# A change to a kernel

A Trainium2 kernel in raw Bass. Each change is traced through the code before it is run; then its result is given, and at the end why.

## The inputs

From the reference program:

~~~python
D_MODEL = 1024
BATCH = 1
SEQ = 512
DEPTH = 2
D_FF = 2816
HEAD_DIM = 64
DA_HEADS = 4
DA_QK = 32
MLA_HEADS = 6
MLA_Q_RANK = 256
MLA_KV_RANK = 128
MLA_NOPE = 64
MLA_ROPE = 32
ROPE_THETA = 10000.0
NSA_HEADS = 6
NSA_KV_HEADS = 2
NSA_GROUP = NSA_HEADS // NSA_KV_HEADS
NSA_CMP_LEN = 32
NSA_CMP_STRIDE = 16
NSA_CMP_HIDDEN = 128
NSA_SLC_LEN = 64
NSA_TOPN = 16
NSA_WINDOW = 512
FORCE_BONUS = 100.0
Q_BLOCK = 128
SLC_Q_BLOCK = 64
NEG_INF = -1e30
RMS_EPS = 1e-6
MIX_WIDTH = (DA_HEADS + MLA_HEADS + NSA_HEADS) * HEAD_DIM
IN_SPLITS = (
    DA_HEADS * 2 * DA_QK,
    DA_HEADS * 2 * DA_QK,
    DA_HEADS * HEAD_DIM,
    MLA_Q_RANK,
    MLA_KV_RANK,
    MLA_ROPE,
    NSA_HEADS * HEAD_DIM,
    NSA_KV_HEADS * HEAD_DIM,
    NSA_KV_HEADS * HEAD_DIM,
    NSA_KV_HEADS * HEAD_DIM,
    NSA_KV_HEADS * HEAD_DIM,
    NSA_KV_HEADS * HEAD_DIM,
    NSA_KV_HEADS * HEAD_DIM,
    3 * NSA_HEADS,
)
D_IN = sum(IN_SPLITS)
_drawn_inputs = setup_inputs
def setup_inputs(seed: int = 0) -> dict:
    key = jax.random.key(seed)
    k = jax.random.split(key, 24)
    def nrm(kk, shape, scale):
        return jax.random.normal(kk, shape, jnp.float32) * scale
    D, F, L = D_MODEL, D_FF, DEPTH
    return {
        "x": nrm(k[0], (BATCH, SEQ, D), 1.0),
        "c": nrm(k[1], (BATCH, D), 1.0),
        "ada_w": nrm(k[2], (L, D, 9 * D), 0.5 * D ** -0.5),
        "ada_b": nrm(k[3], (L, 9 * D), 0.02),
        "norm_ffn1": 1.0 + nrm(k[4], (L, D), 0.01),
        "norm_mix": 1.0 + nrm(k[5], (L, D), 0.01),
        "norm_ffn2": 1.0 + nrm(k[6], (L, D), 0.01),
        "ffn1_w_in": nrm(k[7], (L, D, 2 * F), D ** -0.5),
        "ffn1_w_out": nrm(k[8], (L, F, D), F ** -0.5),
        "ffn2_w_in": nrm(k[9], (L, D, 2 * F), D ** -0.5),
        "ffn2_w_out": nrm(k[10], (L, F, D), F ** -0.5),
        "w_in": nrm(k[11], (L, D, D_IN), D ** -0.5),
        "w_out": nrm(k[12], (L, MIX_WIDTH, D), MIX_WIDTH ** -0.5),
        "da_lambda": nrm(k[13], (L, 4, DA_QK), 0.1),
        "da_subln": 1.0 + nrm(k[14], (L, 2 * DA_QK), 0.01),
        "mla_q_norm": 1.0 + nrm(k[15], (L, MLA_Q_RANK), 0.01),
        "mla_kv_norm": 1.0 + nrm(k[16], (L, MLA_KV_RANK), 0.01),
        "mla_w_uq": nrm(k[17], (L, MLA_Q_RANK, MLA_HEADS * (MLA_NOPE + MLA_ROPE)), MLA_Q_RANK ** -0.5),
        "mla_w_ukv": nrm(k[18], (L, MLA_KV_RANK, MLA_HEADS * (MLA_NOPE + HEAD_DIM)), MLA_KV_RANK ** -0.5),
        "nsa_cmp_pos": nrm(k[19], (L, 2, NSA_CMP_LEN, HEAD_DIM), 0.1),
        "nsa_cmp_w1": nrm(k[20], (L, 2, NSA_CMP_LEN * HEAD_DIM, NSA_CMP_HIDDEN), (NSA_CMP_LEN * HEAD_DIM) ** -0.5),
        "nsa_cmp_w2": nrm(k[21], (L, 2, NSA_CMP_HIDDEN, HEAD_DIM), NSA_CMP_HIDDEN ** -0.5),
        "final_norm": 1.0 + nrm(k[22], (D,), 0.01),
    }
def setup_inputs(seed=0):
    import zlib
    import numpy as np
    out = dict(_drawn_inputs(seed))
    spreads = {}
    factors = {'norm_ffn1': 8.0,
     'norm_mix': 8.0,
     'norm_ffn2': 8.0,
     'da_lambda': 25.524,
     'da_subln': 64.0,
     'mla_q_norm': 8.0,
     'mla_kv_norm': 8.0,
     'nsa_cmp_pos': 6.064,
     'final_norm': 31.521}
    for name, (base, spread) in spreads.items():
        noise = np.random.default_rng([zlib.crc32(name.encode()), seed]).standard_normal(out[name].shape)
        drawn = base * np.exp(spread * noise) if base else spread * noise
        out[name] = __import__('jax').numpy.asarray(drawn.astype(out[name].dtype))
    for name, factor in factors.items():
        out[name] = (out[name] * factor).astype(out[name].dtype)
    return out
~~~

## The kernel

This version passes the check below. Parts that the changes do not touch are left out, as marked.

~~~python
from contextlib import ExitStack
import concourse.bass as bass
from concourse import mybir
F32 = mybir.dt.float32
F32R = mybir.dt.float32r
BF16 = mybir.dt.bfloat16
ACT = mybir.ActivationFunctionType
ALU = mybir.AluOpType
AX = mybir.AxisListType
P = 128
D = 1024
T = 512
L = 2
F = 2816
KT = D // P
FT = F // P
QT = T // P
EPS = 1e-6
BIG = -1e30
ADDS = 5
FLT_MAX = 3.4028234663852886e38
SUB = 64.0
CLAMP = 2e19
DA_H, DA_QK, MLA_H, NSA_H, HD = 4, 32, 6, 6, 64
# ... lines 25 to 30 stand in the diff
FFN_UNITS = FFN_IN + FFN_OUT
MIX_IN, MIX_UP, MIX_OUT = 19, 3, KT
MIX0 = FFN_UNITS
FFN2_0 = MIX0 + MIX_IN + MIX_UP + MIX_OUT
UNITS = FFN2_0 + FFN_UNITS
assert UNITS % RAW == 0 and UNITS % SPLIT == 0
SLOT = OUT_BLOCKS * P
PC = 3
NM = 9 * KT
PIECES = NM // PC
FIRST = 6
AT_START = 3
ADA_AT = {2: 0, 3: 1, 5: 2, 6: 3}
IN_PIECES = 12
CHUNK = PC * P
IN_TILES = ["cq0", "cq1", "ckv", "krg", "aq0", "aq1", "ak0", "ak1", "av0", "av1",
            "nq0", "kc", "vc", "nq1", "nq2", "ks", "kw", "vs", "vw"]
UP0 = 10
UNIT_OF = {n: (i if i < UP0 else i + MIX_UP) for i, n in enumerate(IN_TILES)}
# ... lines 50 to 62 left out
BANK = {n: b for n, b, _ in JOBS}
# ... lines 64 to 76 left out
        self.steps = [(h, i, b) for h in range(heads) for i in range(QT) for b in range(branches)]
# ... lines 78 to 86 left out
def build(nc, a, out):
    with ExitStack() as ctx:
        place = [0]
        where = {}
# ... lines 91 to 98 left out
        place[0] = 16512
        def sb(name, shape, dt=F32):
            t = at(name, place[0], shape, dt)
            place[0] = where[name][1]
            return t
        def sem(name):
            return ctx.enter_context(nc.semaphore(name))
        x = sb("x_res", [P, KT, T])
        h_hi = sb("h_hi", [P, KT, T], F32R)
        h_lo = sb("h_lo", [P, KT, T], F32R)
        raw = [sb(f"raw{i}", [P, SLOT]) for i in range(RAW)]
        w_hi = [sb(f"w_hi{i}", [P, SLOT], F32R) for i in range(SPLIT)]
        w_lo = [sb(f"w_lo{i}", [P, SLOT], F32R) for i in range(SPLIT)]
        ada_raw = sb("ada_raw", [P, KT, CHUNK])
        ada_acc = sb("ada_acc", [P, CHUNK])
        wa = [sb(f"wa{i}", [P, T]) for i in range(2)]
        wb = [sb(f"wb{i}", [P, T]) for i in range(2)]
        ssq = sb("ssq", [P, T])
        diag = sb("diag", [P, QT, P])
        ident = sb("ident", [P, P])
        ones = sb("ones", [P, P])
# ... lines 120 to 124 left out
        mods = sb("mods", [P, NM])
        ada_bias = sb("ada_bias", [P, L * NM + FIRST * PC])
        cond = sb("cond", [P, KT])
        craw = sb("craw", [P, KT])
        gains = sb("gains", [P, L, 3, KT])
# ... lines 130 to 132 left out
        lsum = sb("lsum", [P, L, 2])
        lexp = sb("lexp", [P, L, 2])
# ... lines 135 to 139 left out
        scale_n = sb("scale_n", [P, KT])
        gate_n = sb("gate_n", [P, KT])
        rms4 = sb("rms4", [P, QT])
        rin4 = sb("rin4", [P, QT])
# ... lines 144 to 153 left out
        place[0] = arena
        mix = sb("mix", [P, KT, T])
# ... lines 156 to 158 left out
        probT = [sb(f"probT{i}", [P, QT, P]) for i in range(3)]
        lat_hi = at("lat_hi", where["probT0"][0], [P, 3, T], F32R)
        lat_lo = at("lat_lo", where["mix"][0] + 3 * T * 4, [P, 3, T], F32R)
        mvt = [mix[:, 6, :], mix[:, 7, :]]
        avt = [wb[1][:, :], diag[:, :, :].rearrange("p i q -> p (i q)")]
# ... lines 164 to 169 stand in the diff
        mk = sb("mk", [96, MLA_H, T])
        mv = sb("mv", [P, QT, MLA_H * HD])
        rt1 = wa[0]
        rt2 = wa[1]
        aq = sb("aq", [P, DA_H, T])
        ak = sb("ak", [P, DA_H, T])
        av = sb("av", [P, QT, DA_H * HD])
        ao = sb("ao", [P, 2, T])
        assert place[0] <= limit, place[0] - limit
        place[0] = group
# ... lines 180 to 192 stand in the diff
        vpad = sb("vpad", [96, 2, 3 * HD])
        sce = sb("sce", [P, NSA_H, NCP])
        scp = sb("scp", [P, 2, NSA_H, NCP])
        sc6 = sb("sc6", [P, 4, NSA_H])
        assert place[0] <= limit, place[0] - limit
        bank = [ctx.enter_context(nc.psum_tensor(f"bank{i}", [P, T], F32)) for i in range(8)]
        gate_bank, up_bank = [bank[0], bank[2]], [bank[1], bank[3]]
# ... lines 200 to 211 stand in the diff
        lo_ready = sem("lo_ready")
        unit_done = sem("unit_done")
# ... lines 214 to 217 left out
        acc_step = sem("acc_step")
        colsum_done = sem("colsum_done")
        mods_ready = sem("mods_ready")
        resid_ready = sem("resid_ready")
        sq_ready = sem("sq_ready")
        ssq_ready = sem("ssq_ready")
        stat_ready = sem("stat_ready")
        rms_ready = sem("rms_ready")
        rin_ready = sem("rin_ready")
        diag_ready = sem("diag_ready")
# ... lines 228 to 233 stand in the diff
        setup_a = sem("setup_a")
        job_done = sem("job_done")
# ... lines 236 to 247 left out
        sqb = [wa[0], wa[1], wb[0]]
# ... lines 249 to 260 left out
        mix_ready = sem("mix_ready")
        pool_ready = sem("pool_ready")
        passed = sem("passed")
        out_ready = sem("out_ready")
        out_written = sem("out_written")
        NCONST = 13
        RA, RV = reads(JOBS[-1][0], "A"), reads(JOBS[-1][0], "V")
        block = ctx.enter_context(nc.Block())
        def settled(eng):
# ... lines 270 to 283 stand in the diff
                sp.wait_ge(lo_ready, l * UNITS + u + 1)
                sp.dma_start(raw[u0 % RAW][:, 0:width],
                             src[bass.ds(l * n_src + v, 1), :, :].rearrange("o p c -> p (o c)")
                             ).then_inc(raw_landed[u0 % RAW], 16)
            def stream(l, u0, src, n_src, width, v0=0):
# ... lines 289 to 305 left out
            for k in range(KT):
                sp.wait_ge(out_ready, k + 1)
                sp.dma_start(out[:, k, :], mix[:, k, :]).then_inc(out_written, 16)
            sp.wait_ge(out_written, 16 * KT)
        @block.gpsimd
        def _(pool):
            pool.memset(ones[:, :], 1.0).then_inc(pool_ready, 1)
            pool.memset(eps[:, :], EPS).then_inc(pool_ready, 1)
            pool.memset(eps_sub[:, :], EPS / SUB ** 2).then_inc(pool_ready, 1)
            pool.memset(rms4[:, :], 0.0).then_inc(unit_done, SPLIT)
            pool.memset(rin4[:, :], 0.0).then_inc(lo_ready, RAW)
            pool.memset(diag[:, 0, :], 0.0).then_inc(resid_ready, 3)
            def ada(n):
                pool.wait_ge(acc_step, n * KT + AT_START * KT)
                pool.dma_start(ada_raw[:, :, :], a["ada_w"][bass.ds(n + FIRST, 1), :, :, :].rearrange(
# ... lines 321 to 334 stand in the diff
                with pool.Fori(0, IN_PIECES + 1) as j:
                    ada(l * PIECES + j)
                squares(l * 3 + 1, l * PIECES + IN_PIECES + 1)
                pool.wait_ge(unit_done, l * UNITS + MIX0 + SPLIT)
                settled(pool)
                for r in (0, HD):
                    pool.dma_start(aq[r + DA_QK:r + DA_QK + 2, :, :], a["da_q_rows"]).then_inc(rows_landed, 16)
# ... lines 342 to 348 stand in the diff
                    pool.dma_start(dst, a[src][bass.ds(l, 1), :, :, :].rearrange("o p a b -> p (o a) b")
                                   ).then_inc(nrows_landed, 16)
                for dst, src in [(nq[HD:HD + 2, :, :], a["nsa_q_rows"]),
                                 (nk[HD:HD + 2, :, :, :].rearrange("p a b t -> p (a b) t"), a["nsa_k_rows"]),
                                 (kcmp[HD:HD + 2, :, :], a["cmp_k_rows"])]:
                    pool.dma_start(dst, src).then_inc(nrows_landed, 16)
# ... lines 355 to 359 left out
        def _(pe):
            def block3(dst, slot, b, r_hi, r_lo, first, last, cols=P):
                hi = w_hi[slot][:, b * P:b * P + cols]
                lo = w_lo[slot][:, b * P:b * P + cols]
                pe.matmul(dst, hi, r_hi, start=first, stop=False)
                pe.matmul(dst, hi, r_lo, start=False, stop=False)
                return pe.matmul(dst, lo, r_hi, start=False, stop=last)
            def unit_wait(l, u, j=0):
                pe.wait_ge(lo_ready, l * UNITS + j + u + 1 + RAW)
            def column_sums(steps):
                pe.wait_ge(acc_step, steps)
                for c in range(PC):
                    mm = pe.matmul(ada_bank[:, c:c + 1], ada_acc[:, c * P:(c + 1) * P], ones[:, 0:1],
# ... lines 373 to 395 stand in the diff
                    for n, banks in ((0, gate_bank), (1, up_bank)):
                        u = base + 2 * f + n
                        unit_wait(l, u, it * 2)
                        if n == 0 and f >= 2:
                            pe.wait_ge(prod_ready, (l * 2 + q) * FT + it + f - 1)
                        for k in range(KT):
                            mm = block3(banks[f % 2][:, :], u % SPLIT, k, h_hi[:, k, :], h_lo[:, k, :],
                                        k == 0, k == KT - 1)
                        mm.then_inc(unit_done, 1)
# ... lines 405 to 412 left out
                def out_tile(m, it=0):
                    for n in range(2):
# ... lines 415 to 420 left out
                        for b in range(OUT_BLOCKS):
                            k = n * OUT_BLOCKS + b
                            mm = block3(y_bank[m % 3][:, :], u % SPLIT, b, act_hi[:, k, :], act_lo[:, k, :],
                                        k == 0, k == FT - 1)
                        mm.then_inc(unit_done, 1)
# ... lines 426 to 435 left out
            def job(l, name):
                before = earlier(name)
                if before:
                    if "A" in JOBS[JOB[before]][2]:
                        pe.wait_ge(read_a, l * RA + reads(before, "A"))
# ... lines 441 to 453 stand in the diff
                d = job(l, name)
                settled(pe)
                for i in range(QT):
                    mm = pe.transpose(d[:, i * width:(i + 1) * width], src[rows, i * P:(i + 1) * P],
                                      ident[rows, rows])
                mm.then_inc(job_done, 1)
            def attention(l, g):
# ... lines 461 to 488 left out
                def values(t):
# ... lines 490 to 498 left out
                    for j in range(i + 1):
# ... lines 500 to 505 left out
                        mm = pe.matmul(d, v_op, probT[t % 3][:, j, :], start=(j == 0 and g.kind != "nsa"),
                                       stop=(j == i and b == g.branches - 1))
                    mm.then_inc(pv_done, 1)
                for t in range(g.ahead):
                    scores(t)
                for t in range(g.n):
                    turn(t)
                    if t + g.ahead < g.n:
                        scores(t + g.ahead)
                    if t:
# ... lines 516 to 543 stand in the diff
                        pe.wait_ge(read_a, l * RA + reads(("cq0", "cq1", "ckv")[j], "A"))
                        mm = pe.matmul(d[:, :], ones[:, :], prob[j][:, :], start=(n == 0), stop=(n == len(parts) - 1))
                    mm.then_inc(job_done, 1)
                in_tile(l, "aq0")
# ... lines 548 to 558 left out
                for h in range(MLA_H):
# ... lines 560 to 567 left out
                    mm = block3(d[:, :], u % SPLIT, b0 + 2, lat_hi[:, 2, :], lat_lo[:, 2, :], True, True)
# ... lines 569 to 589 left out
                for name in ("kc", "vc", "nq1"):
                    in_tile(l, name)
                pe.wait_ge(nrows_landed, l * 96 + 96)
                pe.wait_ge(o_copied, l * O_HEADS + MLA_H + DA_H)
                pe.wait_ge(read_v, l * RV + reads("kc", "V"))
                pe.wait_ge(read_a, l * RA + reads("vc", "A"))
# ... lines 596 to 607 stand in the diff
                pe.wait_ge(read_a, l * RA + reads("cmph", "A"))
                d = job(l, "cmpo")
                pe.matmul(d[0:HD, 0:2 * NC], cw2[:, 0, :], chid[:, 0, :], start=True, stop=True)
                for gg in range(2):
                    mm = pe.matmul(d[0:NC, P + gg * HD:P + (gg + 1) * HD], chid[:, 1, gg * NC:(gg + 1) * NC],
                                   cw2[:, 1, :], start=True, stop=True)
                mm.then_inc(job_done, 1)
# ... lines 615 to 617 left out
                for i in range(QT):
                    d = job(l, f"sc{i}")
                    pe.matmul(d[:, 0:NSA_H * NCP], ident_b[:, :], cmask_b[:, i, :], start=True, stop=False)
                    for h in range(NSA_H):
                        mm = pe.matmul(d[:, h * NCP:h * NCP + NC], nq[:, h, i * P:(i + 1) * P], kcmp[:, h // 3, :],
                                       start=False, stop=(h == NSA_H - 1))
                    mm.then_inc(job_done, 1)
                def turn_compressed(i):
                    pe.wait_ge(sc_ready, l * QT + 1 + i)
                    d = job(l, f"pcT{i}")
                    for gg in range(2):
                        mm = pe.transpose(d[0:96, gg * P:(gg + 1) * P],
# ... lines 630 to 673 left out
        def _(act):
            def half(l, u, turn=0, per=0):
# ... lines 676 to 678 left out
                act.wait_ge(unit_done, l * UNITS + turn * per + u + 1)
                act.activation(w_hi[u % SPLIT][:, 0:w], raw[u % RAW][:, 0:w], ACT.Copy).then_inc(hi_ready, 1)
            def root_mean_square(n):
                act.wait_ge(stat_ready, n + 1)
                act.activation(rms4[:, :], norm_bank[:, 0:QT], ACT.Sqrt, bias=eps[:, 0:1], scale=1.0 / D
                               ).then_inc(rms_ready, 1)
            def norm(l, n, shift):
                root_mean_square(l * 3 + n)
                act.wait_ge(vecs_ready, l * 6 + 2 * n + 1)
                for k in range(KT):
                    act.wait_ge(normed, (l * 3 + n) * KT + k + 1)
# ... lines 690 to 696 stand in the diff
            def square(l, p, m, turn=0, per=0):
                act.wait_ge(resid_ready, (l * 3 + p) * KT + turn * per + m + 1 + 3)
                act.wait_ge(ssq_ready, (l * 3 + p + 1) * ADDS + turn * per + m - 2)
                src = x[:, m, :] if not per else x[:, bass.ds(turn * per + m, 1), :].rearrange("p o t -> p (o t)")
                act.activation(sqb[m % 3][:, :], src, ACT.Square).then_inc(sq_ready, 1)
            def ffn(l, q, base):
                def tile(f, turn=0, per=0):
                    for u in (base + 2 * f + 2, base + 2 * f + 3):
                        half(l, u, turn, 2 * per)
                    act.wait_ge(unit_done, l * UNITS + turn * (2 * per) + base + 2 * f + 2 + SPLIT)
                    act.activation(wa[f % 2][:, :], gate_bank[f % 2][:, :], ACT.Silu).then_inc(silu_ready, 1)
                    act.wait_ge(prod_ready, (l * 2 + q) * FT + turn * per + f + 1)
                    dst = act_hi[:, f, :] if not per else \
                        act_hi[:, bass.ds(turn * per + f, 1), :].rearrange("p o t -> p (o t)")
                    act.activation(dst, wb[f % 2][:, :], ACT.Copy).then_inc(act_hi_ready, 1)
# ... lines 712 to 733 left out
            def attention(l, g, between=None):
# ... lines 735 to 750 left out
                def copy_out(h):
                    act.wait_ge(pv_done, l * T_STEPS + g.t0 + (h + 1) * QT * g.branches)
                    n = HEAD0[g.kind] + h
                    dst = ao[(h % 2) * HD:(h % 2 + 1) * HD, h // 2, :] if g.kind == "da" else \
                        mix[(n % 2) * HD:(n % 2 + 1) * HD, n // 2, :]
                    act.activation(dst, bank[6 + h % 2][0:HD, :], ACT.Copy).then_inc(o_copied, 1)
# ... lines 757 to 766 left out
                        between(t)
                copy_out(g.heads - 1)
# ... lines 769 to 783 stand in the diff
                norm(l, 0, 0)
                ffn(l, 0, 0)
                norm(l, 1, 3 * KT)
                def next_half(name):
                    half(l, MIX0 + UNIT_OF[name] + 2)
# ... lines 789 to 794 left out
                act.activation(glog[64:82, :], bank[3][64:82, :], ACT.Copy).then_inc(read_a, 1)
                def differential(name):
                    job_ready(act, l, name)
                    dst, sc = (aq, float(DA_QK ** -0.5)) if name[1] == "q" else (ak, 1.0)
                    for r in range(4):
                        ins = act.activation(dst[(r % 2) * HD:(r % 2) * HD + DA_QK, 2 * int(name[2]) + r // 2, :],
# ... lines 801 to 828 left out
                for h in range(MLA_H):
                    job_ready(act, l, f"ukv{h}")
                    act.activation(mq[0:HD, h, :], bank[h % 2][0:HD, :], ACT.Copy,
                                   scale=float(96 ** -0.5)).then_inc(read_a, 1)
# ... lines 833 to 840 left out
                for j in range(2):
                    act.wait_ge(clamped, l * 2 + j + 1)
                    act.activation(prob[j][:, :], prob[j][:, :], ACT.Square, scale=1.0 / SUB).then_inc(osq_ready, 1)
                def queries(name):
                    next_half(name)
                    job_ready(act, l, name)
                    h, src = 2 * int(name[2]), bank[BANK[name]]
# ... lines 848 to 851 left out
                for j in range(2):
                    job_ready(act, l, f"ast{j}")
                    act.activation(prob[2 + j][:, :], bank[j][:, :], ACT.Sqrt, bias=eps_sub[:, 0:1], scale=1.0 / HD
                                   ).then_inc(read_a, 1)
                next_half("kc")
# ... lines 857 to 873 stand in the diff
                job_ready(act, l, "cmpo")
                act.wait_ge(pool_ready, l + 4)
                act.activation(kcmp[0:HD, :, :], bank[7][0:HD, 0:2 * NC].rearrange("p (g n) -> p g n", g=2),
                               ACT.Copy)
                for g in range(2):
                    for r in range(3):
                        ins = act.activation(vpad[r * NCP:r * NCP + NC, g, r * HD:(r + 1) * HD],
                                             bank[7][0:NC, P + g * HD:P + (g + 1) * HD], ACT.Copy)
                ins.then_inc(read_a, 1)
                def compressed_exp(i):
                    act.wait_ge(read_v, l * RV + reads(f"sc{i}", "V"))
                    act.activation(scp[:, i % 2, :, :], sce[:, :, :], ACT.Exp).then_inc(sc_exp, 1)
                def compressed_turned(i):
                    job_ready(act, l, f"pcT{i}")
                    act.activation(pcT[:, :, i * P:(i + 1) * P],
                                   bank[BANK[f"pcT{i}"]][0:96, 0:2 * P].rearrange("p (g q) -> p g q", g=2),
                                   ACT.Copy).then_inc(read_a, 1)
# ... lines 891 to 929 left out
        def _(dve):
            own = [0]
            def low(l, u, turn=0, per=0):
                w = unit_width(u)
                dve.wait_ge(hi_ready, l * UNITS + turn * per + u + 1)
                dve.tensor_tensor(w_lo[u % SPLIT][:, 0:w], raw[u % RAW][:, 0:w],
                                  w_hi[u % SPLIT][:, 0:w].bitcast(F32), ALU.subtract).then_inc(lo_ready, 1)
            def inverse(n):
                dve.wait_ge(rms_ready, n + 1)
# ... lines 939 to 946 stand in the diff
                dve.wait_ge(mods_ready, l * PIECES + FIRST + (PIECES - FIRST if n else 0))
                dve.scalar_tensor_tensor(scale_n[:, :], mods[:, scale:scale + KT], 1.0,
                                         gains[:, bass.ds(l, 1), n, :].rearrange("p o k -> p (o k)"),
                                         ALU.add, ALU.mult).then_inc(vecs_ready, 1)
                inverse(l * 3 + n)
                def times_inverse(k):
                    dve.tensor_tensor(wa[k % 2][:, :], x[:, k, :], norm_bank[:, :], ALU.mult).then_inc(normed, 1)
                times_inverse(0)
                times_inverse(1)
                for k in range(KT):
                    dve.wait_ge(mod_fp, (l * 3 + n) * KT + k + 1)
                    dve.tensor_tensor(h_lo[:, k, :], wb[k % 2][:, :], h_hi[:, k, :].bitcast(F32),
                                      ALU.subtract).then_inc(h_ready, 1)
# ... lines 960 to 970 left out
            def gate(l, p, factor):
                g = (3 * p + 2) * KT
                dve.wait_ge(mods_ready, l * PIECES + FIRST + {0: 2, 1: PIECES - FIRST, 2: PIECES - FIRST}[p])
                dve.tensor_scalar(gate_n[:, :], mods[:, g:g + KT], factor, None, ALU.mult
# ... lines 975 to 989 stand in the diff
            def modulations(piece, column):
                dve.wait_ge(colsum_done, piece + 1)
                if isinstance(piece, int):
                    dst, bias = mods[:, column:column + PC], ada_bias[:, piece * PC:(piece + 1) * PC]
                else:
                    dst, bias = mods[:, bass.ds(column, PC)], ada_bias[:, bass.ds(piece * PC, PC)]
                dve.tensor_tensor(dst, ada_bank[:, 0:PC], bias, ALU.add).then_inc(mods_ready, 1)
            def ffn(l, q, base):
                def tile(f, turn=0, per=0):
                    ada = q == 0 and per > 0
# ... lines 1000 to 1086 left out
                    if between:
                        between(t)
            def mix_low(l, k):
# ... lines 1090 to 1095 stand in the diff
            dve.tensor_copy(ident_b[:, :], ident[:, :])
            dve.tensor_copy(mask_b[:, :], mix[:, 0, 0:P]).then_inc(setup_v, 1)
            dve.tensor_copy(cmask_b[:, :, :].rearrange("p (a i) n -> p a (i n)", a=2), mix[:, 1:3, 0:2 * NSA_H * NCP]
                            ).then_inc(setup_v, 1)
            dve.wait_ge(setup_v, 1)
            dve.tensor_reduce(lsum[:, :, :], lprod[:, :, :, :], AX.X, ALU.add).then_inc(setup_v, 1)
            dve.wait_ge(setup_a, 2)
            dve.tensor_tensor(ldif[:, :], lexp[:, :, 1], lexp[:, :, 0], ALU.subtract).then_inc(setup_v, 1)
# ... lines 1104 to 1114 stand in the diff
                low(l, 0)
                low(l, 1)
                norm(l, 0)
# ... lines 1118 to 1123 left out
                def latent(j, inv):
                    dve.scalar_tensor_tensor(mix[:, j, :], bank[j][:, :], small[:, bass.ds(l, 1), j:j + 1].rearrange(
                        "p o k -> p (o k)"), inv, ALU.mult, ALU.mult).then_inc(latf_ready, 1)
# ... lines 1127 to 1188 left out
                for j in range(2):
# ... lines 1190 to 1196 left out
                    mine(dve.tensor_tensor(wb[j][:, :], wa[j][:, :], prob[j][:, :], ALU.mult))
                    wait_mine(l)
                    dve.tensor_tensor(mix[:, j, :], ao[:, j, :], wb[j][:, :], ALU.mult).then_inc(ao_done, 1)
                    if j == 0:
# ... lines 1201 to 1207 stand in the diff
                next_low("nq1")
                job_ready(dve, l, "nq1")
                dve.tensor_scalar(nq[0:HD, 2, :], bank[3][0:HD, :], float(HD ** -0.5), None, ALU.mult)
                dve.tensor_scalar(nq[0:HD, 3, :], bank[3][HD:P, :], float(HD ** -0.5), None, ALU.mult
                                  ).then_inc(read_v, 1)
                next_low("nq2")
                def window_keys(name):
                    job_ready(dve, l, name)
                    for g in range(2):
                        ins = dve.tensor_copy(nk[0:HD, int(name == "kw"), g, :],
                                              bank[BANK[name]][g * HD:(g + 1) * HD, :])
                    ins.then_inc(read_v, 1)
# ... lines 1220 to 1291 left out
def kernel(**inputs):
# ... lines 1293 to 1306 left out
    arrays = {}
    arrays["x"] = np.ascontiguousarray(v["x"][0].T.reshape(KT, P, T).transpose(1, 0, 2))
    arrays["c"] = feature(v["c"][0])
    ada = v["ada_w"].reshape(L, KT, P, PIECES, CHUNK).transpose(0, 3, 2, 1, 4)
    ada = ada.reshape(L * PIECES, P, KT, CHUNK)
    arrays["ada_w"] = np.concatenate([ada, ada[:FIRST]])
    bias = feature(v["ada_b"]).reshape(P, L * NM)
# ... lines 1314 to 1339 left out
    arrays["w_up"] = flat(up.transpose(0, 3, 2, 1, 4).reshape(L, MIX_UP, 2, P, 3, P)
                          .transpose(0, 1, 3, 2, 4, 5).reshape(L, MIX_UP, P, 6 * P))
    arrays["w_out"] = flat(units(v["w_out"], P))
# ... lines 1343 to 1349 stand in the diff
        coef[:, i, 0], coef[:, i, 1] = lam_init, (1.0 - lam_init) / SUB
    arrays["coef"] = coef
    arrays["ident"] = np.eye(P, dtype=f32)
    arrays["halves"] = np.kron(np.eye(2, dtype=f32), np.ones((HD, HD), f32))
# ... lines 1354 to 1384 left out
~~~

## The check

Each version is built for the chip and then run in the instruction-level simulator with its race detector on. The run must end, and the outputs must be finite and agree with the reference within bounds. A version can fail by a data race, a semaphore race, a deadlock, NaN or inf, wrong values, a read of memory that it has not written, or a refusal by the build. The simulator fills memory that was never written with NaN and refuses most reads of bytes that still belong to an earlier tile.

## Change 1, to the kernel above

~~~diff
--- before.py
+++ after.py
@@ -25,6 +25,7 @@
 MLA_QR, MLA_KVR, MLA_ROPE = 256, 128, 32
 NC, NCP = 31, 32
 CMP_LEN, CMP_STRIDE = 32, 16
+LAG = 3
 RAW, SPLIT = 3, 2
 FFN_IN, FFN_OUT = 2 * FT, 2 * KT
 OUT_BLOCKS = FT // 2
@@ -164,6 +165,8 @@
         glog = wb[0]
         ada_start = at("ada_start", where["mix"][1], [P, FIRST, KT, CHUNK])
         assert where["ada_start"][1] <= where["act_lo"][1]
+        start_acc = [ada_acc[:, :], mix[:, 5, 0:CHUNK], mix[:, 6, 0:CHUNK]]
+        start_row = mix[0:1, 7, 0:CHUNK]
         group = place[0]
         limit = where["act_lo"][1]
         mq = sb("mq", [96, MLA_H, T])
@@ -180,13 +183,12 @@
         nq = sb("nq", [HD + 2, NSA_H, T])
         nk = sb("nk", [HD + 2, 2, 2, T])
         nv = sb("nv", [P, 2, QT, P])
-        kc2 = sb("kc2", [P, 2, 2, T])
+        kc2 = sb("kc2", [P, 2, 2, T + 2 * CMP_STRIDE])
         cw1 = sb("cw1", [P, 2, 16 * P])
         pcT = at("pcT", where["cw1"][0], [96, 2, T])
+        assert place[0] <= where["ao"][0]
         nvt = sb("nvt", [P, T])
-        assert place[0] <= where["ao"][0]
         cw2 = sb("cw2", [P, 2, HD])
-        cpos = sb("cpos", [P, 2, 16])
         cposh = sb("cposh", [P, 2])
         chid = sb("chid", [P, 2, 2 * NC])
         kcmp = sb("kcmp", [HD + 2, 2, NC])
@@ -200,12 +202,14 @@
         y_bank = [bank[4], bank[5], bank[0]]
         norm_bank = bank[6]
         ada_bank = bank[7]
+        c_landed = sem("c_landed")
         const_landed = sem("const_landed")
         x_landed = sem("x_landed")
         raw_landed = [sem(f"raw_landed{i}") for i in range(RAW)]
         ada_landed = sem("ada_landed")
         start_landed = [sem(f"start_landed{i}") for i in range(FIRST)]
-        start_sums = sem("start_sums")
+        row_done = sem("row_done")
+        row_copied = sem("row_copied")
         rows_landed = sem("rows_landed")
         nrows_landed = sem("nrows_landed")
         hi_ready = sem("hi_ready")
@@ -228,6 +232,7 @@
         bcast_ready = sem("bcast_ready")
         normed = sem("normed")
         mod_fp = sem("mod_fp")
+        h_hi_ready = sem("h_hi_ready")
         h_ready = sem("h_ready")
         vecs_ready = sem("vecs_ready")
         setup_v = sem("setup_v")
@@ -270,14 +275,16 @@
             eng.sem_inc(passed, 1)
         @block.sync
         def _(sp):
+            sp.dma_start(craw[:, :], a["c"]).then_inc(c_landed, 16)
             for k in range(KT):
                 sp.dma_start(x[:, k, :], a["x"][:, k, :]).then_inc(x_landed, 16)
-            for dst, src in [(craw[:, :], "c"), (ada_bias[:, :], "ada_b"), (gains[:, :, :, :], "gains"),
+            for dst, src in [(ada_bias[:, :], "ada_b"), (gains[:, :, :, :], "gains"),
                              (fgain[:, :], "fgain"), (small[:, :, :], "small"), (coef[:, :, :], "coef"),
                              (lamw[:, :, :, :], "lam"), (ident[:, :], "ident"), (halves[:, :], "halves"),
                              (rope[:, :], "rope"), (valid[:, :], "valid"), (mix[:, 0, 0:P], "mask"),
                              (mix[:, 1:3, 0:2 * NSA_H * NCP], "cmask")]:
                 sp.dma_start(dst, a[src]).then_inc(const_landed, 16)
+            sp.wait_ge(start_landed[3], 16)
             def load(l, u0, src, n_src, width, u_in, j=None):
                 u = u0 if j is None else u0 + j
                 v = u_in if j is None else u_in + j
@@ -321,14 +328,18 @@
                     "o p k c -> p (o k) c")).then_inc(ada_landed, 16)
             def squares(n, piece=None):
                 for m in range(1, ADDS + 1):
-                    if piece is not None:
-                        ada(piece + m - 1)
+                    if piece is not None and m < ADDS:
+                        if m == 1:
+                            ada(piece)
+                        ada(piece + m)
                     pool.wait_ge(sq_ready, n * KT + m + 1)
                     if m > 1:
                         pool.wait_ge(ssq_ready, n * ADDS + m - 1)
                     pool.tensor_tensor(ssq[:, :], sqb[0][:, :] if m == 1 else ssq[:, :], sqb[m % 3][:, :],
                                        ALU.add).then_inc(ssq_ready, 1)
             for p in range(FIRST):
+                if p >= 2:
+                    pool.wait_ge(start_landed[p - 2], 16)
                 pool.dma_start(ada_start[:, p, :, :], a["ada_w"][p, :, :, :]).then_inc(start_landed[p], 16)
             squares(0)
             with pool.Fori(0, L) as l:
@@ -342,7 +353,7 @@
                     pool.dma_start(ak[r + DA_QK:r + DA_QK + 2, :, :], a["da_k_rows"]).then_inc(rows_landed, 16)
                 pool.wait_ge(pv_done, l * T_STEPS + MLA.n + DA.n)
                 settled(pool)
-                for dst, src in [(cw1[:, :, :], "cmp_w1"), (cw2[:, :, :], "cmp_w2"), (cpos[:, :, :], "cmp_pos")]:
+                for dst, src in [(cw1[:, :, :], "cmp_w1"), (cw2[:, :, :], "cmp_w2"), (kc2[:, :, :, T:T + 2 * CMP_STRIDE].rearrange("p a g t -> p (a g) t"), "cmp_pos")]:
                     if src == "cmp_w2":
                         pool.wait_ge(ao_done, l * 2 + 2)
                         settled(pool)
@@ -373,23 +384,33 @@
                                    start=True, stop=True)
                 mm.then_inc(colsum_done, 1)
             def norm(n):
-                pe.wait_ge(sq_ready, n * KT + KT)
-                pe.wait_ge(ssq_ready, n * (ADDS) + ADDS)
+                for j, sq in enumerate((ssq, sqb[6 % 3], sqb[7 % 3])):
+                    if j == 0:
+                        pe.wait_ge(ssq_ready, n * ADDS + ADDS)
+                    else:
+                        pe.wait_ge(sq_ready, n * KT + 6 + j)
+                    for i in range(QT):
+                        mm = pe.matmul(norm_bank[:, i:i + 1], sq[:, i * P:(i + 1) * P], ones[:, 0:1],
+                                       start=(j == 0 and i == 0), stop=(j == 2))
+                mm.then_inc(stat_ready, 1)
                 for i in range(QT):
-                    for j, sq in enumerate((ssq, sqb[6 % 3], sqb[7 % 3])):
-                        mm = pe.matmul(norm_bank[:, i:i + 1], sq[:, i * P:(i + 1) * P], ones[:, 0:1],
-                                       start=(j == 0), stop=(j == 2))
-                mm.then_inc(stat_ready, 1)
-                pe.wait_ge(diag_ready, n + 1)
-                for i in range(QT):
+                    pe.wait_ge(diag_ready, n * QT + i + 1)
                     mm = pe.matmul(norm_bank[:, i * P:(i + 1) * P], ones[:, :], diag[:, i, :], start=True, stop=True)
                 mm.then_inc(bcast_ready, 1)
+            def as_they_come(n, k, parts):
+                pe.wait_ge(h_hi_ready, n * KT + k + 1)
+                for d, s in parts:
+                    pe.matmul(d, w_hi[s][:, k * P:(k + 1) * P], h_hi[:, k, :], start=(k == 0), stop=False)
+                    pe.matmul(d, w_lo[s][:, k * P:(k + 1) * P], h_hi[:, k, :], start=False, stop=False)
+                pe.wait_ge(h_ready, n * KT + k + 1)
+                for d, s in parts:
+                    mm = pe.matmul(d, w_hi[s][:, k * P:(k + 1) * P], h_lo[:, k, :], start=False, stop=(k == KT - 1))
+                return mm
             def ffn(l, q, base):
                 unit_wait(l, base + 1)
                 for k in range(KT):
-                    pe.wait_ge(h_ready, (l * 3 + 2 * q) * KT + k + 1)
-                    for d, s in ((gate_bank[0], base % SPLIT), (up_bank[0], (base + 1) % SPLIT)):
-                        mm = block3(d[:, :], s, k, h_hi[:, k, :], h_lo[:, k, :], k == 0, k == KT - 1)
+                    mm = as_they_come(l * 3 + 2 * q, k, ((gate_bank[0][:, :], base % SPLIT),
+                                                         (up_bank[0][:, :], (base + 1) % SPLIT)))
                     if k == KT - 1:
                         mm.then_inc(unit_done, 2)
                 def tile(f, it=0):
@@ -441,13 +462,26 @@
                     if "V" in JOBS[JOB[before]][2]:
                         pe.wait_ge(read_v, l * RV + reads(before, "V"))
                 return bank[JOBS[JOB[name]][1]]
-            def in_tile(l, name, first_layer_tile=False):
+            def first_tiles(l, one, two):
+                u, v = MIX0 + UNIT_OF[one], MIX0 + UNIT_OF[two]
+                unit_wait(l, v)
+                d, e = job(l, one), job(l, two)
+                def behind(k):
+                    return block3(e[:, :], v % SPLIT, k, h_hi[:, k, :], h_lo[:, k, :], k == 0, k == KT - 1)
+                for k in range(KT):
+                    mm = as_they_come(l * 3 + 1, k, ((d[:, :], u % SPLIT),))
+                    if k == KT - 1:
+                        mm.then_inc(unit_done, 1)
+                    if k >= LAG:
+                        behind(k - LAG)
+                for k in range(KT - LAG, KT):
+                    mm = behind(k)
+                mm.then_inc(unit_done, 1)
+            def in_tile(l, name):
                 u = MIX0 + UNIT_OF[name]
                 unit_wait(l, u)
                 d = job(l, name)
                 for k in range(KT):
-                    if first_layer_tile:
-                        pe.wait_ge(h_ready, (l * 3 + 1) * KT + k + 1)
                     mm = block3(d[:, :], u % SPLIT, k, h_hi[:, k, :], h_lo[:, k, :], k == 0, k == KT - 1)
                 mm.then_inc(unit_done, 1)
             def turn_values(l, name, src, rows, width):
@@ -516,28 +550,32 @@
                         values(t - 1)
                 values(g.n - 1)
             pe.wait_ge(pool_ready, 2)
-            pe.wait_ge(const_landed, 16 * NCONST)
             pe.wait_ge(setup_a, 1)
-            for p in range(FIRST):
-                if p % 2 == 0:
-                    if p:
-                        pe.wait_ge(mods_ready, p)
-                    column_sums((p // 2 + 1) * KT)
-                else:
-                    pe.wait_ge(start_landed[p], 16)
-                    pe.wait_ge(mods_ready, p)
-                    for c in range(PC):
-                        for k in range(KT):
-                            mm = pe.matmul(ada_bank[:, c:c + 1], ada_start[:, p, k, c * P:(c + 1) * P],
-                                           cond[:, k:k + 1], start=(k == 0), stop=(k == KT - 1))
-                    mm.then_inc(colsum_done, 1)
-            pe.wait_ge(mods_ready, FIRST)
+            for p in range(1, FIRST, 2):
+                pe.wait_ge(start_landed[p], 16)
+                for k in range(KT):
+                    mm = pe.matmul(bank[p // 2][0:1, 0:CHUNK], cond[:, k:k + 1], ada_start[:, p, k, :],
+                                   start=(k == 0), stop=(k == KT - 1))
+                mm.then_inc(row_done, 1)
+                pe.wait_ge(acc_step, (p // 2 + 1) * KT)
+                for c in range(PC):
+                    j = (p - 1) * PC + c
+                    mm = pe.matmul(ada_bank[:, j:j + 1], start_acc[p // 2][:, c * P:(c + 1) * P], ones[:, 0:1],
+                                   start=True, stop=True)
+                mm.then_inc(colsum_done, 1)
+                pe.wait_ge(row_copied, p // 2 + 1)
+                for c in range(PC):
+                    j = p * PC + c
+                    mm = pe.matmul(ada_bank[:, j:j + 1], start_row[:, c * P:(c + 1) * P], ones[0:1, 0:1],
+                                   start=True, stop=True)
+                mm.then_inc(colsum_done, 1)
             with pe.Fori(0, L) as l:
                 norm(l * 3)
                 ffn(l, 0, 0)
                 norm(l * 3 + 1)
-                for name in IN_TILES[:4]:
-                    in_tile(l, name, name == "cq0")
+                first_tiles(l, "cq0", "cq1")
+                for name in IN_TILES[2:4]:
+                    in_tile(l, name)
                 def latent_sums(name, parts):
                     d = job(l, name)
                     for n, j in enumerate(parts):
@@ -596,12 +634,9 @@
                 d = job(l, "cmph")
                 for c in range(2):
                     for n in range(16):
-                        pe.matmul(d[:, c * P:c * P + 1], cw1[:, c, n * P:(n + 1) * P], cpos[:, c, n:n + 1],
-                                  start=(n == 0), stop=(n == 15))
-                    for n in range(16):
-                        mm = pe.matmul(d[:, c * P + 8:c * P + 8 + 2 * NC].rearrange("p (g n) -> p g n", g=2),
+                        mm = pe.matmul(d[:, c * P:c * P + 2 * (NC + 2)].rearrange("p (g n) -> p g n", g=2),
                                        cw1[:, c, n * P:(n + 1) * P],
-                                       kc2[:, c, :, 2 * n:2 * n + CMP_STRIDE * (NC - 1) + 1:CMP_STRIDE],
+                                       kc2[:, c, :, 2 * n:2 * n + CMP_STRIDE * (NC + 1) + 1:CMP_STRIDE],
                                        start=(n == 0), stop=(n == 15))
                 mm.then_inc(job_done, 1)
                 in_tile(l, "nq2")
@@ -690,7 +725,8 @@
                     if k >= 2:
                         act.wait_ge(h_ready, (l * 3 + n) * KT + k - 1)
                     act.activation(h_hi[:, k, :], wa[k % 2][:, :], ACT.Identity,
-                                   bias=mods[:, shift + k:shift + k + 1], scale=scale_n[:, k:k + 1])
+                                   bias=mods[:, shift + k:shift + k + 1], scale=scale_n[:, k:k + 1]
+                                   ).then_inc(h_hi_ready, 1)
                     act.activation(wb[k % 2][:, :], wa[k % 2][:, :], ACT.Identity,
                                    bias=mods[:, shift + k:shift + k + 1], scale=scale_n[:, k:k + 1]
                                    ).then_inc(mod_fp, 1)
@@ -769,15 +805,21 @@
             def mix_half(l, k):
                 act.activation(h_hi[:, k, :], mix[:, k, :], ACT.Copy).then_inc(mix_hi_ready, 1)
             act.wait_ge(pool_ready, 3)
-            act.wait_ge(const_landed, 16 * NCONST)
+            act.wait_ge(c_landed, 16)
             act.activation(cond[:, :], craw[:, :], ACT.Silu).then_inc(setup_a, 1)
-            act.wait_ge(setup_v, 4)
-            act.activation(lexp[:, :, :], lsum[:, :, :], ACT.Exp).then_inc(setup_a, 1)
             act.wait_ge(x_landed, 16 * KT)
             for m in range(KT):
                 if m >= 3:
                     act.wait_ge(ssq_ready, m - 2)
                 act.activation(sqb[m % 3][:, :], x[:, m, :], ACT.Square).then_inc(sq_ready, 1)
+            for p in range(FIRST // 2):
+                act.wait_ge(row_done, p + 1)
+                if p:
+                    act.wait_ge(colsum_done, 2 * p)
+                act.activation(start_row, bank[p][0:1, 0:CHUNK], ACT.Copy).then_inc(row_copied, 1)
+                if p == 1:
+                    act.wait_ge(setup_v, 4)
+                    act.activation(lexp[:, :, :], lsum[:, :, :], ACT.Exp).then_inc(setup_a, 1)
             with act.Fori(0, L) as l:
                 half(l, 0)
                 half(l, 1)
@@ -857,17 +899,19 @@
                 next_half("vc")
                 job_ready(act, l, "vc")
                 for g in range(2):
-                    act.activation(kc2[0:HD, 1, g, :], bank[5][g * HD:(g + 1) * HD, :], ACT.Copy)
+                    act.activation(kc2[0:HD, 1, g, 0:T], bank[5][g * HD:(g + 1) * HD, :], ACT.Copy)
                     ins = act.activation(kc2[HD:P, 1, g, 0:T - 1], bank[5][g * HD:(g + 1) * HD, 1:T], ACT.Copy)
                 ins.then_inc(read_a, 1)
                 next_half("nq1")
                 job_ready(act, l, "cmph")
                 for c in range(2):
-                    ins = act.activation(cposh[:, c:c + 1], bank[6][:, c * P:c * P + 1], ACT.Copy)
+                    ins = act.activation(cposh[:, c:c + 1], bank[6][:, c * P + NC + 1:c * P + NC + 2], ACT.Copy)
                 ins.then_inc(own_a, 1)
                 act.wait_ge(own_a, l + 1)
                 for c in range(2):
-                    ins = act.activation(chid[:, c, :], bank[6][:, c * P + 8:c * P + 8 + 2 * NC],
+                    ins = act.activation(chid[:, c, :].rearrange("p (g n) -> p g n", g=2),
+                                         bank[6][:, c * P:c * P + 2 * (NC + 2)].rearrange(
+                                             "p (g n) -> p g n", g=2)[:, :, 0:NC],
                                          ACT.Gelu_apprx_tanh, bias=cposh[:, c:c + 1])
                 ins.then_inc(read_a, 1)
                 queries("nq2")
@@ -939,8 +983,8 @@
                 dve.reciprocal(rin4[:, :], rms4[:, :]).then_inc(rin_ready, 1)
                 dve.wait_ge(rin_ready, n + 1)
                 for i in range(QT):
-                    ins = dve.tensor_scalar(diag[:, i, :], ident[:, :], rin4[:, i:i + 1], None, ALU.mult)
-                ins.then_inc(diag_ready, 1)
+                    dve.tensor_scalar(diag[:, i, :], ident[:, :], rin4[:, i:i + 1], None, ALU.mult
+                                      ).then_inc(diag_ready, 1)
                 dve.wait_ge(bcast_ready, n + 1)
             def norm(l, n):
                 scale = (3 * n + 1) * KT
@@ -975,15 +1019,15 @@
                                   ).then_inc(vecs_ready, 1)
                 dve.wait_ge(vecs_ready, l * 6 + 2 * p + 2)
                 settled(dve)
-            def ada_steps(src, steps):
+            def ada_steps(src, steps, acc=None):
+                acc = ada_acc[:, :] if acc is None else acc
                 for k in range(KT):
                     if k == 0:
-                        dve.tensor_scalar(ada_acc[:, :], src[:, 0, :], cond[:, 0:1], None, ALU.mult
-                                          ).then_inc(acc_step, 1)
+                        dve.tensor_scalar(acc, src[:, 0, :], cond[:, 0:1], None, ALU.mult).then_inc(acc_step, 1)
                     else:
                         dve.wait_ge(acc_step, steps + k)
-                        dve.scalar_tensor_tensor(ada_acc[:, :], src[:, k, :], cond[:, k:k + 1],
-                                                 ada_acc[:, :], ALU.mult, ALU.add).then_inc(acc_step, 1)
+                        dve.scalar_tensor_tensor(acc, src[:, k, :], cond[:, k:k + 1], acc, ALU.mult, ALU.add
+                                                 ).then_inc(acc_step, 1)
             def ada_piece(n):
                 dve.wait_ge(ada_landed, n * 16 + 16)
                 ada_steps(ada_raw, n * KT + AT_START * KT)
@@ -1090,6 +1134,12 @@
                 dve.wait_ge(mix_hi_ready, l * KT + k + 1)
                 dve.tensor_tensor(h_lo[:, k, :], mix[:, k, :], h_hi[:, k, :].bitcast(F32), ALU.subtract
                                   ).then_inc(mix_ready, 1)
+            def start_steps(n):
+                dve.wait_ge(start_landed[2 * n], 16)
+                ada_steps(ada_start[:, 2 * n, :, :], n * KT, start_acc[n])
+            dve.wait_ge(setup_a, 1)
+            start_steps(0)
+            start_steps(1)
             dve.wait_ge(const_landed, 16 * NCONST)
             dve.tensor_tensor(lprod[:, :, :, :], lamw[:, :, 0:4:2, :], lamw[:, :, 1:4:2, :], ALU.mult
                               ).then_inc(setup_v, 1)
@@ -1104,11 +1154,10 @@
             dve.wait_ge(setup_v, 5)
             dve.tensor_tensor(neg_lam[:, :], ldif[:, :], coef[:, :, 0], ALU.subtract)
             dve.tensor_tensor(dagain[:, :], small[:, :, 3], coef[:, :, 1], ALU.mult).then_inc(setup_v, 1)
-            for p in range(FIRST):
-                if p % 2 == 0:
-                    dve.wait_ge(start_landed[p], 16)
-                    ada_steps(ada_start[:, p, :, :], p // 2 * KT)
-                modulations(p, p * PC)
+            start_steps(2)
+            dve.wait_ge(colsum_done, FIRST)
+            dve.tensor_tensor(mods[:, 0:FIRST * PC], ada_bank[:, 0:FIRST * PC], ada_bias[:, 0:FIRST * PC], ALU.add
+                              ).then_inc(mods_ready, FIRST)
             dve.wait_ge(x_landed, 16 * KT)
             with dve.Fori(0, L) as l:
                 own[0] = 0
@@ -1201,7 +1250,7 @@
                         next_low("kc")
                 job_ready(dve, l, "kc")
                 for g in range(2):
-                    dve.tensor_copy(kc2[0:HD, 0, g, :], bank[4][g * HD:(g + 1) * HD, :])
+                    dve.tensor_copy(kc2[0:HD, 0, g, 0:T], bank[4][g * HD:(g + 1) * HD, :])
                     ins = dve.tensor_copy(kc2[HD:P, 0, g, 0:T - 1], bank[4][g * HD:(g + 1) * HD, 1:T])
                 ins.then_inc(read_v, 1)
                 next_low("vc")
@@ -1343,7 +1392,9 @@
     arrays["cmp_w1"] = np.ascontiguousarray(
         v["nsa_cmp_w1"].reshape(L, 2, 16, P, P).transpose(0, 3, 1, 2, 4)).reshape(L, P, 2, 16 * P)
     arrays["cmp_w2"] = np.ascontiguousarray(v["nsa_cmp_w2"].transpose(0, 2, 1, 3))
-    arrays["cmp_pos"] = np.ascontiguousarray(v["nsa_cmp_pos"].reshape(L, 2, 16, P).transpose(0, 3, 1, 2))
+    pos = np.zeros((L, P, 2, 2, CMP_STRIDE, 2), np.float32)
+    pos[..., 0] = v["nsa_cmp_pos"].reshape(L, 2, 16, P).transpose(0, 3, 1, 2)[:, :, :, None, :]
+    arrays["cmp_pos"] = pos.reshape(L, P, 4, 2 * CMP_STRIDE)
     coef = np.zeros((P, L, 2), f32)
     for i in range(L):
         lam_init = 0.8 - 0.6 * np.exp(-0.3 * i)
~~~

### Trace

1. Hunks in order.
- `LAG = 3`; `start_acc` in `ada_acc` and `mix[:, 5..6]`; `start_row` in `mix[0:1, 7]`.
- `kc2` grows to T+32 columns, `cpos` goes, and the `ao` assert moves above `nvt`.
- Semaphores `c_landed`, `row_done`, `row_copied`, `h_hi_ready` arrive; `start_sums` goes.
- SP: `craw` moves out of the constant list to `c_landed`; SP then waits on `start_landed[3]`.
- Pool: `squares` issues `ada` one piece earlier; the start DMAs are paced; `cmp_pos` goes into `kc2`.
- PE: `norm` by j then i; `as_they_come`; `first_tiles`; start pieces through banks 0 to 2 and bank 7; `cmph` over 33 columns per group.
- ACT: `h_hi_ready`, a new start sequence, `cposh`/`chid` slices.
- DVE: `diag_ready` per i, `start_steps`, a single `mods` add.
- Host: `cmp_pos` is interleaved with zeros.

2. Space. `nq` 12288, `nk` 8192, `nv` 4096, `kc2` 2·2·544·4 = 8704, `cw1` 16384: `nvt` starts at group+49664 and ends at 51712. `ao` starts after `mq` 12288, `mk` 12288, `mv` 6144, `aq` 8192, `ak` 8192, `av` 4096, at 51200. The moved assert holds (49664), but `nvt` now covers 512 bytes of `ao[:, 0]`. Can it be written early? `vs` follows `cmph` on PE, which waits `read_v` for `kc`; DVE reads `kc` after both `mix[:, j, :], ao[:, j, :]` products. That orders it. Net growth is 512−128 = 384 bytes; the final limit uses lines left out.

3. `cmph`. For n=0 the columns are 0, 16, ..., 512; for n=15 they are 30, ..., 542, below 544. That is 33 = NC+2 columns. Column 32 reads T+2n, which is position n; column 31 reads 2n+496, even, so the unwritten upper-half column 511 is never read. The output is 66 columns from c·128, and `cposh` reads c·128+32. The host array (L,P,2,2,16,2) reshaped to (L,P,4,32) matches the DMA. There are still six DMAs, 96 on `nrows_landed`. This closes.

4. `norm` on PE. Only j=0, i=0 has `start`. The Trainium skill's PSUM page says the first flag clears the bits of the bank over the written quadrants, so i=1..3 overwrite clear columns and j=1,2 add. `sqb[0]` and `sqb[1]` are covered by `sq_ready` n·8+7 and n·8+8. `diag_ready` counts four per norm, matching n·QT+i+1.

5. `as_they_come` and `first_tiles`. For n=0, k=0, PE waits `h_hi_ready` 1, then `h_ready` 1; for k=7 both are 8. `behind(k - 3)` uses an h already waited for. Units 60 and 61 sit in slots 0 and 1. `cq0` and `cq1` are read from banks 0 and 1 by `latent(j)`, so the open groups do not share a bank. `next_half` prepares u+2, so unit 61 is expected before `cq0` is consumed; the DVE lines for that are left out.

6. Start pieces. For p=1 PE forms row 0 in bank 0 and increments `row_done` to 1, then waits `acc_step` 8 from `start_steps(0)` and writes bank 7 columns 0..2, then waits `row_copied` 1 and writes columns 3..5. ACT reuses `start_row` only after `colsum_done` 2p. For p=5 the waits are `acc_step` 24 and `row_copied` 3, ending at `colsum_done` 6. The operands are legal: `cond[:, k:k+1]` gives one output partition, and `start_row` with `ones[0:1, 0:1]` contracts over one partition. `acc_step` 24 needs `start_steps(2)`, which stands behind DVE's constant setup, so that setup must complete.

7. The constant setup. DVE's `dve.wait_ge(const_landed, 16 * NCONST)` remains as context between `start_steps(1)` and `lprod`. Is the count still reached? Before the change the SP list held `c`, `ada_b`, `gains`, `fgain`, `small`, `coef`, `lam`, `ident`, `halves`, `rope`, `valid`, `mask`, `cmask`: 13 DMAs, 13·16 = 208, and the printed `NCONST = 13` agrees. The change sends `craw` to `c_landed` and leaves `ada_b` through `cmask`: 12 DMAs, 12·16 = 192. No hunk alters `NCONST = 13`, so the wait still asks for 208. The passing version's 13 is fully explained by its list, so an extra unseen increment would have made that wait pass early; none is printed. The value stops at 192.

8. What follows. DVE stops before `lprod`, so `setup_v` never reaches 4. ACT copies rows 0 and 1 (their `row_done` values need only `start_steps(0)` and PE's first trip), then stops at `act.wait_ge(setup_v, 4)`. `start_steps(2)` never runs, `acc_step` stays at 16, and PE stops at 24 with p=5, its `row_done` 3 already given. `mods_ready` never reaches 6. The removed PE and ACT waits on `const_landed` do not help, since DVE keeps its own.

9. Remaining place: `squares`. At m=1 Pool now issues `ada(piece)` and `ada(piece + 1)`, and the second waits until DVE has consumed `piece` before the first add. ACT's `square` m waits for add m−2, so this tightens the chain through the FFN output tiles. DVE's use of `ADA_AT` is left out, so this stays open, and it lies after the stop in step 8 anyway.

10. Weighing. The arithmetic and new buffers close. The certain fault, on every schedule, is DVE waiting for 208 on a semaphore that receives 192 in all; ACT and PE then wait on DVE. It is met during start-up, before any output is written. The forecast is a hang.

Verdict before the run: it deadlocks (chance of passing: 4 in 100).

### Result

The version deadlocked.

~~~text
DeadlockException: Deadlock detected!
simulate(): machine quiescent with 42 timeline(s) still parked — deadlock:
  core 0 I-1127: parked on SemWait { wait: SyncWait { sync_type: semaphore, id: 124, ant_name: Some("acc_step"), wait_mode: sem_ge_imm, wait_value: Some(24), wait_reg: None }, receive_overhead_ns: 29 }
  core 0 I-11337: parked on SemWait { wait: SyncWait { sync_type: semaphore, id: 118, ant_name: Some("lo_ready"), wait_mode: sem_ge_reg, wait_value: None, wait_reg: Some("SP_tmp_176") }, receive_overhead_ns: 0 }
  core 0 I-11392: parked on SemWait { wait: SyncWait { sync_type: semaphore, id: 124, ant_name: Some("acc_step"), wait_mode: sem_ge_reg, wait_value: None, wait_reg: Some("Pool_tmp_766") }, receive_overhead_ns: 8 }
  core 0 I-6078: parked on SemWait { wait: SyncWait { sync_type: semaphore, id: 140, ant_name: Some("setup_v"), wait_mode: sem_ge_imm, wait_value: Some(4), wait_reg: None }, receive_overhead_ns: 8 }
[cut]
~~~

## Why change 1 failed

Another version passed the same check. Against the failing version:

~~~diff
--- before.py
+++ after.py
@@ -268,7 +268,7 @@
         passed = sem("passed")
         out_ready = sem("out_ready")
         out_written = sem("out_written")
-        NCONST = 13
+        NCONST = 12
         RA, RV = reads(JOBS[-1][0], "A"), reads(JOBS[-1][0], "V")
         block = ctx.enter_context(nc.Block())
         def settled(eng):
@@ -391,7 +391,7 @@
                         pe.wait_ge(sq_ready, n * KT + 6 + j)
                     for i in range(QT):
                         mm = pe.matmul(norm_bank[:, i:i + 1], sq[:, i * P:(i + 1) * P], ones[:, 0:1],
-                                       start=(j == 0 and i == 0), stop=(j == 2))
+                                       start=(j == 0 and i == 0), stop=(j == 2 and i == QT - 1))
                 mm.then_inc(stat_ready, 1)
                 for i in range(QT):
                     pe.wait_ge(diag_ready, n * QT + i + 1)
~~~

The start-up wait count no longer matches its increments. The change takes `craw` out of the SP list and sends it to `c_landed`, leaving 12 transfers on `const_landed`, from `ada_b` to `cmask`. Each adds 16, so the semaphore ends at 192. `NCONST = 13` stays, and DVE still runs `dve.wait_ge(const_landed, 16 * NCONST)`, asking for 208.

DVE has done `start_steps(0)` and `start_steps(1)`, so `acc_step` is 16. It never reaches `lprod` or `start_steps(2)`. PE parks at `acc_step` 24 in the p=5 trip (I-1127), and ACT at `setup_v` 4 (I-6078), both printed. DVE's own line is likely in the cut part. Pool (I-11392) and SP (I-11337) wait on `acc_step` and `lo_ready`, also likely behind DVE.

The kernel before the change had 13 transfers in the list, so 208 was reached. `NCONST = 12` cures it: the wait again means that all listed constants have landed. The `stop` edit in `norm` does not bear on this.

The rule comes from the code's own arithmetic: a wait above the sum of all its semaphore's increments is never met. A chip would hang as well, since the Trainium skill's page on debugging hangs names unsatisfiable semaphore waits as a cause (not run).

The trace in hindsight. The forecast was right. Step 7 decided it by counting the list: 13·16 = 208 before, 12·16 = 192 after. Step 8 then placed the stops at `acc_step` 24 and `setup_v` 4, as the message prints. Step 2 rests on left-out lines for who writes `nvt` and where `vs` stands. Step 5 rests on the unprinted `JOBS` for the banks, and flagged the left-out DVE lines. Step 9 left the earlier `ada` issue open. The passing version keeps those lines, which settles these doubts in the simulator only.

To carry over. When a DMA is moved from one completion semaphore to another, recount the increments left on the old semaphore and compare them with every remaining wait, including a named constant that the diff does not touch.
